# Gated linear attention, squared-ReLU MLP and gated per-layer embedding for one layer

A Trainium2 kernel in Tile, and a series of changes to it. Each change is traced through the code, then its result is given.

The kernel normalises 512 tokens of width 2048, runs four heads of gated linear attention, then a squared-ReLU MLP and a gated embedding. Operands are split into a rounded high part and a remainder, and most products are three TensorE matmuls accumulated in PSUM. The MLP forms seven products per pair of row blocks from precomputed sums, walks a `work` list of up groups and down slices, and defers each group's evacuation through `todo`. Almost all operands share 34 `spool` slots of 4 KiB per partition; weights pass through `raw`, `whi` and `wlo`, residuals through `ld` and `ld2`, and hidden values through DRAM tiles. Dependencies are tracked automatically, slots of a tag are given in the order of first writes, and `tc.keep_in_program_order` holds chosen instructions behind work written before them on the same engine.

## The inputs

The reference program's inputs, by name, type and shape:

~~~text
x: float32 [1, 512, 2048]
p: float32 [1, 1, 512, 256]
norm_mix: float32 [1, 2048]
norm_mlp: float32 [1, 2048]
norm_ple: float32 [1, 2048]
norm_final: float32 [2048]
w_up: float32 [1, 2048, 8192]
w_down: float32 [1, 8192, 2048]
w_ple_proj: float32 [1, 256, 2048]
w_ple_gate: float32 [1, 2048, 2048]
gla_w_in: float32 [1, 2048, 6160]
gla_w_gk2: float32 [1, 16, 1024]
gla_b_gk: float32 [1, 1024]
gla_gn: float32 [1, 512]
gla_w_out: float32 [1, 2048, 2048]
hgrn_lb_logits: float32 [1, 2048]
hgrn_w_in: float32 [0, 2048, 8192]
hgrn_gn: float32 [0, 128]
hgrn_w_out: float32 [0, 2048, 2048]
ssm_w_in: float32 [0, 2048, 10304]
ssm_conv_w: float32 [0, 4, 6144]
ssm_conv_b: float32 [0, 6144]
ssm_dt_bias: float32 [0, 64]
ssm_a_log: float32 [0, 64]
ssm_d: float32 [0, 64]
ssm_norm: float32 [0, 4096]
ssm_w_out: float32 [0, 4096, 2048]
~~~

## The kernel

This version passes the check below. Parts that the changes do not touch are left out, as marked.

~~~python
from contextlib import ExitStack
import numpy as np
import concourse.bass as bass
import concourse.tile as tile
from concourse import mybir
from concourse._compat import with_exitstack
F32 = mybir.dt.float32
F32R = mybir.dt.float32r
U8 = mybir.dt.uint8
I32 = mybir.dt.int32
AF = mybir.ActivationFunctionType
ALU = mybir.AluOpType
P = 128
T = 512
D = 2048
DFF = 8192
NK = D // P
NTT = T // P
H = 4
DK = 256
DV = 512
RANK = 16
PLE = 256
EPS = 1e-6
QUARTERS = (16, 4, 1)
REGIONS = ((0, 96), (96, 160), (160, 192))
NKP = NK // 2
HT = T // 2
NG = DFF // 256
SLICES = (3, 3, 3, 3, 4)
PLAIN = (0, 7)
_INS = [
    "x", "p", "norm_mix", "norm_mlp", "norm_ple", "norm_final", "w_up", "w_down",
    "w_ple_proj", "w_ple_gate", "gla_w_in", "gla_w_gk2", "gla_b_gk", "gla_gn", "gla_w_out",
]
def shape_constants():
    ident = np.eye(P, dtype=np.float32)
    restart = np.ones((P, T), np.float32)
    restart[:, ::P] = 0.0
    s = np.arange(P)[:, None]
    masks = []
    for h in QUARTERS:
        m = np.zeros((P, 2, 192), np.float32)
        for i, (a, b) in enumerate(REGIONS):
            blk = np.arange(b - a) // ((3 - i) * h)
            m[:, :, a:b] = ((s // (4 * h) == blk) & (s % (4 * h) // h == i))[:, None, :]
        masks.append(m.reshape(P, -1))
    masks.append(np.tile(np.eye(P, dtype=np.float32), (1, NTT)))
    return ident, restart, np.ascontiguousarray(np.concatenate(masks, axis=1))
@with_exitstack
def trunk_kernel(ctx, tc, a, out):
    nc = tc.nc
    const = ctx.enter_context(tc.tile_pool(name="const", bufs=1))
    wpool = ctx.enter_context(tc.tile_pool(name="wpool", bufs=1))
    spool = ctx.enter_context(tc.tile_pool(name="spool", bufs=34))
    small = ctx.enter_context(tc.tile_pool(name="small", bufs=8))
    scope = ExitStack()
    acon = scope.enter_context(tc.tile_pool(name="acon", bufs=1))
    apool = scope.enter_context(tc.tile_pool(name="apool", bufs=2))
    mm = ctx.enter_context(tc.tile_pool(name="mm", bufs=6, space=bass.MemoryType.PSUM))
    at = ctx.enter_context(tc.tile_pool(name="at", bufs=2, space=bass.MemoryType.PSUM))
    dram = ctx.enter_context(tc.tile_pool(name="dram", bufs=1, space=bass.MemoryType.DRAM))
    def slot(shape, name, dtype=F32):
        return spool.tile(shape, dtype, tag="s", name=name)
    def tiny(shape, name):
        return small.tile(shape, F32, tag="tiny", name=name)
    def bank(name):
        return mm.tile([P, 512], F32, tag="mm", name=name)
    def abank(name):
        return at.tile([P, 512], F32, tag="at", name=name)
    ident = const.tile([P, P], F32, name="ident")
    nc.sync.dma_start(ident, a["c_ident"])
    ones = const.tile([P, P], F32, name="ones")
    nc.vector.memset(ones, 1.0)
    VOFF = {}
    vcols = const.tile([P, 64], F32, name="vcols")
# ... lines 77 to 80 left out
    vrows = [const.tile([n, P], F32, name=f"vrows{b}") for b, n in enumerate((16, off - 16))]
# ... lines 82 to 85 left out
    def vec_columns(b):
        n, o = ((16, 0), (off - 16, 16))[b]
        ps = bank(f"ps_vec{b}")
        nc.tensor.transpose(out=ps[:, :n], in_=vrows[b], identity=ident[:n, :n])
        nc.vector.tensor_copy(vcols[:, o:o + n], ps[:, :n])
    def vec(n, k):
        return vcols[:, VOFF[n] + k:VOFF[n] + k + 1]
    restart = acon.tile([P, T], F32, name="restart")
    masks = acon.tile([P, 384 * len(QUARTERS) + T], U8, name="masks")
    att_diag = acon.tile([P, T], F32, name="att_diag")
# ... lines 96 to 98 left out
    xT_d = dram.tile([NK, P, T], F32, name="xT_d")
    gated_d = dram.tile([NK, P, T], F32, name="gated_d")
    h_d = dram.tile([NKP, P, 2, T], F32, name="h_d")
    z_d = dram.tile([NG, P, 2, T], F32, name="z_d")
    zd_d = dram.tile([NG, P, 4, HT], F32, name="zd_d")
    pp_d = dram.tile([NTT, P, D], F32, name="pp_d")
    wpool.tile([P, 2048], F32, tag="raw", name="raw_size", bufs=3)
    def wtile(shape, tag, name, dtype=F32):
        return wpool.tile(shape, dtype, tag=tag, name=name, bufs={"raw": 3, "whi": 4, "wlo": 4, "ld": 2}[tag])
    def load_w(src, shape, name):
        raw = wtile(shape, "raw", f"raw_{name}")
        nc.sync.dma_start(raw, src)
        hi = wtile(shape, "whi", f"whi_{name}", F32R)
        nc.scalar.copy(hi, raw)
        lo = wtile(shape, "wlo", f"wlo_{name}", F32R)
        nc.vector.tensor_tensor(out=lo, in0=raw, in1=hi.bitcast(F32), op=ALU.subtract)
        return hi, lo
    def w_rows(w, k0, nk, c0, nc_):
        return w[k0 * P:(k0 + nk) * P, c0:c0 + nc_].rearrange("(k p) c -> p k c", p=P)
    def mm3(ps, wa, wb, first, last):
        nc.tensor.matmul(ps, lhsT=wa[0], rhs=wb[0], start=first, stop=False)
        nc.tensor.matmul(ps, lhsT=wa[0], rhs=wb[1], start=False, stop=False)
        nc.tensor.matmul(ps, lhsT=wa[1], rhs=wb[0], start=False, stop=last)
    def hl(t):
        return t[:, 0, :], t[:, 1, :]
    def step(bg):
        if bg is not None:
            next(bg, None)
    def proj_a(w, k0, xs, c0, ncols, evac, bg=None, name="pa"):
        n = len(xs)
        for g in range(ncols // 256):
            pss = [bank(f"ps_{name}{g}_{i}") for i in range(2)]
            for k4 in range(n // 4):
                hi, lo = load_w(w_rows(w, k0 + 4 * k4, 4, c0 + 256 * g, 256), [P, 4, 256], f"{name}{g}_{k4}")
                for kk in range(4):
                    k = 4 * k4 + kk
                    for i in range(2):
                        s = slice(i * P, (i + 1) * P)
                        mm3(pss[i], (hi[:, kk, s], lo[:, kk, s]), hl(xs[k]), k == 0, k == n - 1)
                step(bg)
            for i in range(2):
                evac(2 * g + i, pss[i])
    def proj_b(w, xs, c0, evac, bg=None, name="pb"):
        n = len(xs)
        pss = [bank(f"ps_{name}_{t}") for t in range(NTT)]
# ... lines 144 to 154 left out
    def rstd_of(ssum, n, w, name):
        ms = tiny([P, w], f"ms_{name}")
        nc.vector.tensor_scalar(out=ms, in0=ssum, scalar1=1.0 / n, scalar2=EPS, op0=ALU.mult, op1=ALU.add)
        hb = small.tile([P, w], I32, tag="tiny", name=f"hb_{name}")
# ... lines 159 to 170 left out
    def token_sums(sq, name):
        ps = abank(f"ps_ts_{name}")
        for t in range(NTT):
            nc.tensor.matmul(ps[:, t:t + 1], lhsT=sq[:, t * P:(t + 1) * P], rhs=ones[:, :1], start=True, stop=True)
        return ps[:, :NTT]
    def bcast(r, dst, name):
        dg = slot([P, NTT, P], f"dg_{name}")
        nc.vector.tensor_tensor(
            out=dg, in0=ident.unsqueeze(1).broadcast_to([P, NTT, P]),
            in1=r.unsqueeze(2).broadcast_to([P, NTT, P]), op=ALU.mult)
        ps = abank(f"ps_bc_{name}")
        nc.tensor.matmul(ps, lhsT=ones, rhs=dg.rearrange("p a b -> p (a b)"), start=True, stop=True)
        nc.scalar.copy(dst, ps)
    x2 = a["x"].rearrange("o t d -> (o t) d")
    w_in = a["gla_w_in"].rearrange("o k c -> (o k) c")
    rb = const.tile([P, T], F32, name="rb")
    rtok = const.tile([P, NTT], F32, name="rtok")
    rinv = const.tile([P, NTT], F32, name="rinv")
    ssq = const.tile([P, 8, NTT], F32, name="ssq")
    X = [None] * NK
    def load(shape, name):
        return wtile(shape, "ld", name)
    xc = [None] * (NK // 2)
    def x_load(cc):
        xc[cc] = slot([P, NTT, 256], f"x_{cc}")
        tc.keep_in_program_order(
            nc.sync.dma_start(xc[cc], x2[:, cc * 256:(cc + 1) * 256].rearrange("(j p) c -> p j c", p=P)))
    def x_tile(k):
        ps = abank(f"ps_xT{k}")
        for j in range(NTT):
            nc.tensor.transpose(
                out=ps[:, j * P:(j + 1) * P], in_=xc[k // 2][:, j, (k % 2) * P:(k % 2 + 1) * P], identity=ident)
        if k == 0:
            vec_columns(0)
        xt = slot([P, 2, T], f"X_{k}", F32R)
        nc.scalar.activation(out=xt[:, 0, :], in_=ps, func=AF.Copy, scale=vec("norm_mix", k))
        nc.vector.scalar_tensor_tensor(
            out=xt[:, 1, :], in0=ps, scalar=vec("norm_mix", k), in1=xt[:, 0, :].bitcast(F32),
            op0=ALU.mult, op1=ALU.subtract)
        X[k] = xt
        raw = slot([P, T], f"xr_{k}")
        nc.vector.tensor_copy(raw, ps)
        nc.gpsimd.dma_start(xT_d[k], raw)
    def x_squares(cc):
        junk = slot([P, NTT, 256], f"xsq_{cc}")
        for j in range(NTT):
            nc.scalar.activation(
                out=junk[:, j, :], in_=xc[cc][:, j, :], func=AF.Square, accum_out=ssq[:, cc, j:j + 1])
    q = [None] * H
    k_ = [None] * H
    v = [None] * H
    og = [None] * H
    c_ = [None] * H
    def evac_q(h):
        q[h] = slot([P, 2, T], f"q_{h}")
        def f(i, ps):
            nc.vector.scalar_tensor_tensor(
                out=q[h][:, i, :], in0=ps, scalar=DK ** -0.5, in1=rb, op0=ALU.mult, op1=ALU.mult)
        return f
    def evac_k(h):
        k_[h] = slot([P, 2, T], f"k_{h}")
        def f(i, ps):
            nc.vector.tensor_tensor(out=k_[h][:, i, :], in0=ps, in1=rb, op=ALU.mult)
        return f
    LAG = 6
    ps_lr = bank("ps_lr")
    pss = [bank(f"ps_qk0_{i}") for i in range(4)]
    wqk = [None] * (NK // 4)
    def qk_weights(k4):
        wqk[k4] = [
            load_w(w_rows(w_in, 4 * k4, 4, 1024 * b, 256), [P, 4, 256], f"qk0_{b}_{k4}") for b in range(2)]
    def low_rank(k):
        wt = ws[k // 8][:, k % 8, :]
        if k:
            nc.tensor.matmul(ps_lr[:96, :], lhsT=wt[:, :96], rhs=X[k][:, 1, :], start=False, stop=False)
        nc.tensor.matmul(ps_lr, lhsT=wt, rhs=X[k][:, 0, :], start=k == 0, stop=k == NK - 1)
        if not k:
            nc.tensor.matmul(ps_lr[:96, :], lhsT=wt[:, :96], rhs=X[k][:, 1, :], start=False, stop=False)
    x_load(0)
    x_tile(0)
    lr_raw = slot([P, NK, RANK], "lr_raw")
    nc.scalar.dma_start(lr_raw, w_in[:, 6144:6160].rearrange("(k p) c -> p k c", p=P))
    qk_weights(0)
    x_tile(1)
    x_load(1)
    x_load(2)
    x_squares(0)
    ready = 2
    for k in range(NK):
        if k % 4 == 1 and k < NK - 3:
            qk_weights(k // 4 + 1)
        for i in range(4):
            hi, lo = wqk[k // 4][i // 2]
            s = slice((i % 2) * P, (i % 2 + 1) * P)
            mm3(pss[i], (hi[:, k % 4, s], lo[:, k % 4, s]), hl(X[k]), k == 0, k == NK - 1)
        if k == 0:
            vec_columns(1)
            ws = []
            for b in range(2):
                t = slot([P, NK // 2, P], f"lr_w{b}", F32R)
                nc.vector.memset(t.bitcast(F32), 0.0)
                nc.vector.tensor_copy(t, t.bitcast(F32))
                src = lr_raw[:, b * 8:(b + 1) * 8, :]
                for o in (0, 32, 64):
                    nc.scalar.copy(t[:, :, o:o + RANK], src)
                nc.vector.tensor_tensor(out=t[:, :, 96:96 + RANK], in0=src, in1=t[:, :, 0:RANK].bitcast(F32), op=ALU.subtract)
                ws.append(t)
        if k >= LAG:
            low_rank(k - LAG)
        for _ in range(2):
            if ready < NK:
                if ready % 2 == 0 and ready // 2 + 2 < NK // 2:
                    x_load(ready // 2 + 2)
                x_tile(ready)
                if ready % 2:
                    x_squares(ready // 2)
                ready += 1
        if k == 2:
            w2_raw = slot([P, 1024], "w2_raw")
            nc.gpsimd.memset(w2_raw, 0.0)
            for b in (0, 32, 64, 96):
                nc.gpsimd.dma_start(w2_raw[b:b + RANK, :], a["gla_w_gk2"].rearrange("o r c -> (o r) c"))
            W2 = slot([P, 1024], "W2", F32R)
            nc.scalar.copy(W2, w2_raw)
            nc.vector.tensor_tensor(out=W2[64:96, :], in0=w2_raw[64:96, :], in1=W2[64:96, :].bitcast(F32), op=ALU.subtract)
            nc.gpsimd.dma_start(restart, a["c_restart"])
            nc.gpsimd.memset(att_diag, 0.0)
            nm = a["c_masks"].shape[1]
            for o in range(0, nm, 1024):
                w = min(1024, nm - o)
                mf = slot([P, w], f"mask_f{o}")
                nc.gpsimd.dma_start(mf, a["c_masks"][:, o:o + w])
                nc.gpsimd.tensor_copy(masks[:, o:o + w], mf)
        if k == NK - 4:
            ssum = tiny([P, NTT], "ssum_x")
            nc.vector.tensor_reduce(out=ssum, in_=ssq.rearrange("p c j -> p j c"), axis=mybir.AxisListType.X, op=ALU.add)
            r = rstd_of(ssum, D, NTT, "x")
            nc.vector.tensor_copy(rtok, r)
            nc.vector.tensor_scalar(out=rinv, in0=ssum, scalar1=1.0 / D, scalar2=EPS, op0=ALU.mult, op1=ALU.add)
            nc.vector.tensor_tensor(out=rinv, in0=rinv, in1=rtok, op=ALU.mult)
            bcast(rtok, rb, "x")
    for k in range(NK - LAG, NK):
        low_rank(k)
    fq, fk = evac_q(0), evac_k(0)
    lrs = slot([P, T], "lrs")
    nc.vector.tensor_tensor(out=lrs, in0=ps_lr, in1=rb, op=ALU.mult)
    L = slot([P, T], "L", F32R)
    nc.scalar.copy(L, lrs)
    nc.vector.tensor_tensor(out=L[32:64, :], in0=lrs[32:64, :], in1=L[32:64, :].bitcast(F32), op=ALU.subtract)
    for i in range(2):
        fq(i, pss[i])
    for i in range(2):
        fk(i, pss[2 + i])
    def decay(h):
# ... lines 325 to 327 left out
        for d in range(2):
            f = 2 * h + d
            ps = bank(f"ps_z{h}_{d}")
            nc.tensor.matmul(ps, lhsT=W2[:, f * P:(f + 1) * P], rhs=L, start=True, stop=True)
            nc.scalar.activation(out=av[:, d, :], in_=ps, func=AF.Abs, bias=vec("gla_b_gk", f))
            nc.vector.tensor_scalar(
                out=mn[:, d, :], in0=ps, scalar1=vec("gla_b_gk", f), scalar2=0.0, op0=ALU.add, op1=ALU.min)
        yield
        nc.scalar.activation(out=av, in_=av, func=AF.Exp, scale=-1.0)
# ... lines 337 to 344 left out
    AH = [None] * 3
    def scores(h):
# ... lines 347 to 366 left out
        def put64():
            nc.vector.tensor_copy(
                att_diag.rearrange("p (j t) -> p j t", t=P)[:64, :, 64:],
                ps[:64, :256].rearrange("p (j t) -> p j t", t=64))
        def make(n):
# ... lines 372 to 383 left out
            qt = apool.tile([P, 2, NTT, 192], F32, tag="qt", name=f"qt_{h}_{n}")
            def region(i):
                a, b = REGIONS[i]
                return qt.rearrange("p d j x -> p (d j) x")[:, :, a:b].rearrange(
                    "p g (b f t) -> p g b f t", f=3 - i, t=n)
            def later(x, i):
                return x.rearrange("p d (g b f t) -> p (d g) b f t", g=NTT, f=4, t=n)[:, :, :, i + 1:, :]
# ... lines 391 to 398 left out
        def use(n, kt, qt):
            pss = [abank(f"ps_l{n}_{h}_{b}") for b in range(2)]
            for j in range(NTT):
                for d in range(2):
                    nc.tensor.matmul(
                        pss[j // 2][:, (j % 2) * 192:(j % 2 + 1) * 192], lhsT=kt[:, d, j * P:(j + 1) * P],
                        rhs=qt[:, d, j, :], start=d == 0, stop=d == 1)
            return pss
        def put(n, pss):
            m0 = 384 * QUARTERS.index(n)
            for b in range(2):
                for i, (x, y) in enumerate(REGIONS):
                    def cut(t):
                        return t.rearrange("p (g x) -> p g x", g=2)[:, :, x:y].rearrange(
                            "p g (b f t) -> p g b f t", f=3 - i, t=n)
                    nc.vector.copy_predicated(
                        out=att_diag[:, b * 256:(b + 1) * 256].rearrange(
                            "p (g b f t) -> p g b f t", g=2, f=4, t=n)[:, :, :, i + 1:, :],
                        mask=cut(masks[:, m0:m0 + 384]), data=cut(pss[b][:, :384]))
# ... lines 418 to 450 left out
        def off(dst, sj, t0, nt):
            for d in range(2):
                nc.tensor.matmul(
                    dst, lhsT=ek[:, d, sj * P:(sj + 1) * P], rhs=eq[:, d, t0 * P:(t0 + nt) * P],
                    start=d == 0, stop=d == 1)
# ... lines 456 to 477 left out
    G = [None] * H
    def evac_v(h):
        v[h] = [None] * NTT
        def f(t, ps):
            r = rtok[:, t:t + 1]
            if t == NTT - 1:
                vt = slot([P, DV], f"v_{h}_{t}")
                nc.scalar.activation(out=vt, in_=ps, func=AF.Copy, scale=r)
            else:
                vt = slot([P, 2, DV], f"v_{h}_{t}", F32R)
                nc.scalar.activation(out=vt[:, 0, :], in_=ps, func=AF.Copy, scale=r)
                nc.vector.scalar_tensor_tensor(
                    out=vt[:, 1, :], in0=ps, scalar=r, in1=vt[:, 0, :].bitcast(F32), op0=ALU.mult, op1=ALU.subtract)
            v[h][t] = vt
        return f
    def evac_og(h):
        G[h] = [slot([P, 2, T], f"og_{h}_{b}") for b in range(2)]
        def f(i, ps):
            g = G[h][i // 2]
            nc.vector.tensor_tensor(out=g[:, i % 2, :], in0=ps, in1=rb, op=ALU.mult)
            if i % 2:
                sg = slot([P, 2, T], f"sg_{h}_{i // 2}")
                nc.scalar.activation(out=sg, in_=g, func=AF.Sigmoid)
                for b in range(2):
                    nc.vector.scalar_tensor_tensor(
                        out=g[:, b, :], in0=sg[:, b, :], scalar=vec("gla_gn", i - 1 + b), in1=g[:, b, :],
                        op0=ALU.mult, op1=ALU.mult)
        return f
    GH = [None] * NK
    def load_gated(i):
        t = slot([P, 2, T], f"GH_{i}", F32R)
        nc.gpsimd.dma_start(t[:, 1, :].bitcast(F32), gated_d[i])
        split_gated(i, t[:, 1, :].bitcast(F32), t)
    def split_gated(i, src, t=None):
        if t is None:
            t = slot([P, 2, T], f"GH_{i}", F32R)
        nc.scalar.copy(t[:, 0, :], src)
        nc.vector.tensor_tensor(out=t[:, 1, :], in0=src, in1=t[:, 0, :].bitcast(F32), op=ALU.subtract)
        GH[i] = t
    def outputs(h):
        acc = slot([P, T], f"oacc_{h}")
        ys = [slot([P, 2, T], f"y_{h}_{b}") for b in range(2)]
        for i in range(4):
            ps = bank(f"ps_o{h}_{i}")
            s = slice(i * P, (i + 1) * P)
            for j in range(3):
                mm3(ps[:, j * P:], (v[h][j][:, 0, s], v[h][j][:, 1, s]), hl(AH[j]), j == 0, False)
            nc.tensor.matmul(ps[:, 3 * P:], lhsT=v[h][3][:, s], rhs=att_diag[:, 3 * P:], start=False, stop=True)
            if i == 0:
                nc.scalar.activation(out=acc, in_=ps, func=AF.Square)
            else:
                sq = slot([P, T], f"osq_{h}_{i}")
                nc.scalar.activation(out=sq, in_=ps, func=AF.Square)
# ... lines 531 to 546 left out
    def chain(*gens):
        for g in gens:
            if g is not None:
                yield from g
    def drain(g):
        for _ in g:
            pass
    for h in range(H):
        if h:
            bg = chain(outputs(h - 1), decay(h))
            proj_a(w_in, 0, X, 256 * h, 256, evac_q(h), bg, f"q{h}_")
            proj_a(w_in, 0, X, 1024 + 256 * h, 256, evac_k(h), bg, f"k{h}_")
            drain(bg)
            bg = scores(h)
        else:
            bg = chain(decay(h), scores(h))
        proj_b(w_in, X, 2048 + 512 * h, evac_v(h), bg, f"v{h}")
        proj_a(w_in, 0, X, 4096 + 512 * h, 512, evac_og(h), bg, f"og{h}_")
        drain(bg)
    bg = outputs(H - 1)
    for i in range(12):
        load_gated(i)
        step(bg)
    drain(bg)
    scope.close()
    mpool = ctx.enter_context(tc.tile_pool(name="mpool", bufs=1))
    def temp(name):
        return mpool.tile([P, T], F32, tag="d", name=name)
    def wide(name):
        return mpool.tile([P, 8, HT], F32, tag="w", name=name)
    acc2 = mpool.tile([P, T], F32, tag="acc2", name="acc2")
    def load2(shape, name):
        return mpool.tile(shape, F32, tag="ld2", name=name)
    def add_squares(src, name, first):
        if first:
            nc.scalar.activation(out=acc2, in_=src, func=AF.Square)
        else:
            sq = temp(f"sq_{name}")
            nc.scalar.activation(out=sq, in_=src, func=AF.Square)
            nc.vector.tensor_tensor(out=acc2, in0=acc2, in1=sq, op=ALU.add)
    S3, S1, R2, R4, A11, A12, A22 = range(7)
    spare = {}
    def operand_slots(kp, name):
        sums_ = [slot([P, 4, HT], f"{name}S{p}_{kp}", F32R) for p in range(2)]
        if kp % 2 == 0:
            b_ = [slot([P, 4, HT], f"{name}A{p}_{kp}", F32R) for p in range(2)]
            spare[name] = b_
            runs = [[(0, 3, b_[p][:, 0:3, :])] for p in range(2)]
# ... lines 595 to 602 left out
        return sums_, runs, [(where[0][o], where[1][o]) for o in range(7)]
    def operands(kp, u, d, name):
        sums_, runs, ops = operand_slots(kp, name)
        ub = u.rearrange("p k (h t) -> p (k h) t", h=2)
        nc.vector.tensor_tensor(out=d[:, 0:2, :], in0=ub[:, 0:2, :], in1=ub[:, 1:4:2, :], op=ALU.subtract)
        nc.vector.tensor_tensor(out=d[:, 2, :], in0=ub[:, 0, :], in1=d[:, 1, :], op=ALU.subtract)
        nc.vector.tensor_tensor(out=d[:, 3, :], in0=ub[:, 2, :], in1=d[:, 2, :], op=ALU.subtract)
        nc.scalar.copy(sums_[0], d)
        nc.vector.tensor_tensor(out=sums_[1], in0=d, in1=sums_[0].bitcast(F32), op=ALU.subtract)
        for (o, n, hi), (_, _, lo) in zip(*runs):
            for first, m, blk in ((0, 1, 0), (1, 1, 2), (2, 1, 3)) if n < 3 else ((0, 1, 0), (1, 2, 2)):
                if not o <= first < o + n:
                    continue
                src = ub[:, blk:blk + m, :]
                f = first - o
                nc.scalar.copy(hi[:, f:f + m, :], src)
                nc.vector.tensor_tensor(
                    out=lo[:, f:f + m, :], in0=src, in1=hi[:, f:f + m, :].bitcast(F32), op=ALU.subtract)
        return ops
# ... lines 622 to 624 left out
    PRODUCTS = ((A11, B11), (R2, T2), (S3, T3), (S1, T1), (A12, B21), (R4, B22), (A22, T4))
    BANK = ((0, 0), (0, 1), (1, 0), (1, 1), (2, 0), (2, 1), (3, 0))
    def chunk_sums(w, k4, g, name):
        raw = wtile([P, 2, 8, P], "raw", f"raw_{name}")
        rows = raw.rearrange("p q (k b n) c -> p (q k) b (n c)", k=2, b=2)
        nc.sync.dma_start(rows[:, :, 0, :], w_rows(w, 4 * k4, 4, 256 * g, 256))
        tc.keep_in_program_order(nc.vector.tensor_tensor(
            out=raw[:, :, 2:4, :], in0=raw[:, :, 1:5:3, :], in1=raw[:, :, 0:1, :].broadcast_to([P, 2, 2, P]),
            op=ALU.add))
        nc.vector.tensor_tensor(out=raw[:, :, 6, :], in0=raw[:, :, 2, :], in1=raw[:, :, 4, :], op=ALU.add)
        nc.vector.tensor_tensor(out=raw[:, :, 7, :], in0=raw[:, :, 6, :], in1=raw[:, :, 5, :], op=ALU.add)
        return raw
    work = []
    for g in range(NG):
        for k4 in range(NK // 4):
            work.append((0, g, k4, k4 == 0, k4 == NK // 4 - 1))
    c0 = 0
    for s_, nc_ in enumerate(SLICES):
        for g in range(NKP) if s_ else (0, 7, 1, 2, 3, 4, 5, 6):
            for j in range(nc_):
                work.append((1 + s_, g, c0 + j, j == 0, j == nc_ - 1))
        c0 += nc_
    def raw_of(n):
        if n >= len(work):
            return None
        stage, g, k4, _, _ = work[n]
        if stage == 0:
            return chunk_sums(w_up, k4, g, f"up{g}_{k4}")
        if g not in PLAIN:
            return chunk_sums(w_dn, k4, g, f"dn{g}_{k4}")
    late = {}
    XOPS = [None] * NKP
    first_raw = []
    def scale_out(i, h):
        nc.vector.scalar_tensor_tensor(
            out=late["u"][:, i % 2, :], in0=h, scalar=vec("norm_mlp", i), in1=rb, op0=ALU.mult, op1=ALU.mult)
    def evac_out(i, ps):
        kp = i // 2
        if i % 2 == 0:
            late["x"] = (load2 if kp == 5 else load)([P, 2, T], f"xres_{kp}")
            nc.gpsimd.dma_start(late["x"], xT_d[i:i + 2].rearrange("k p t -> p k t"))
            if kp in (5, 6):
                late["u"] = late["x"]
            else:
                late["w"] = wide(f"u_{kp}")
                late["u"] = late["w"][:, 0:4, :].rearrange("p (a h) t -> p a (h t)", a=2)
            late[kp] = late["u"]
        h = late["x"][:, i % 2, :]
        nc.vector.tensor_tensor(out=h, in0=ps, in1=h, op=ALU.add)
        add_squares(h, f"mlp_{i}", i == 0)
        if kp not in (5, 6):
            scale_out(i, h)
        if i % 2:
            nc.gpsimd.dma_start(h_d[kp], late["x"])
            if kp in (5, 6):
                for j in range(2):
                    scale_out(i - 1 + j, late["x"][:, j, :])
            if i == 13:
                first_raw.append(raw_of(0))
            if kp < 5:
                XOPS[kp] = operands(kp, late["u"], late["w"][:, 4:8, :], "X")
    w_out = a["gla_w_out"].rearrange("o k c -> (o k) c")
    proj_a(w_out, 0, GH, 0, D, evac_out, None, "wo")
    F2 = []
    g2 = mpool.tile([P, T], F32, tag="g2", name="g2")
    def rest_of_scale():
        ssum = token_sums(acc2, "mlp")
        ms = tiny([P, NTT], "ms2")
        nc.vector.tensor_scalar(out=ms, in0=ssum, scalar1=1.0 / D, scalar2=EPS, op0=ALU.mult, op1=ALU.add)
        r = rstd_of(ssum, D, NTT, "mlp")
        f = tiny([P, NTT], "f")
        nc.vector.tensor_tensor(out=f, in0=r, in1=rinv, op=ALU.mult)
        ft = tiny([P, NTT], "ft")
        nc.vector.tensor_tensor(out=ft, in0=f, in1=f, op=ALU.mult)
        F2.append(mpool.tile([P, T], F32, tag="acc2", name="f2"))
        bcast(ft, F2[0], "f2")
        gi_ = tiny([P, NTT], "gi")
        nc.vector.tensor_tensor(out=gi_, in0=ms, in1=r, op=ALU.mult)
        nc.vector.tensor_tensor(out=gi_, in0=gi_, in1=rtok, op=ALU.mult)
        gt = tiny([P, NTT], "gt")
        nc.vector.tensor_tensor(out=gt, in0=gi_, in1=gi_, op=ALU.mult)
        bcast(gt, g2, "g2")
    def group_banks(g, name):
        out_ = []
        for b in range(4):
            pool, tag = (at, "at") if g % 2 and b > 1 else (mm, "mm")
            out_.append(pool.tile([P, 2, HT], F32, tag=tag, name=f"ps_{name}_{b}"))
        return out_
    def chunk(ps, raw, k4, xops, first, last, name):
        for q_ in range(2):
            hi = wtile([P, 8, P], "whi", f"whi_{name}_{q_}", F32R)
            nc.scalar.copy(hi[:, 1:8, :], raw[:, q_, 1:8, :])
            lo = wtile([P, 8, P], "wlo", f"wlo_{name}_{q_}", F32R)
            nc.vector.tensor_tensor(
                out=lo[:, 1:8, :], in0=raw[:, q_, 1:8, :], in1=hi[:, 1:8, :].bitcast(F32), op=ALU.subtract)
            for n, (xa, wb) in enumerate(PRODUCTS):
                b, half = BANK[n]
                xh, xl = xops[2 * k4 + q_][xa]
                dst = ps[b][:, half, :]
                nc.tensor.matmul(
                    dst, lhsT=hi[:, wb, :], rhs=xh, start=first and q_ == 0 and half == 0, stop=False)
                nc.tensor.matmul(dst, lhsT=hi[:, wb, :], rhs=xl, start=False, stop=False)
                nc.tensor.matmul(
                    dst, lhsT=lo[:, wb, :], rhs=xh, start=False, stop=last and q_ == 1 and (b == 3 or half == 1))
    def combine(ps, name):
        e = wide(f"e_{name}")
        nc.scalar.copy(e[:, 4, :], ps[0][:, 0, :])
        nc.vector.tensor_tensor(out=e[:, 7, :], in0=ps[0][:, 1, :], in1=e[:, 4, :], op=ALU.subtract)
        nc.vector.tensor_tensor(out=e[:, 6, :], in0=e[:, 7, :], in1=ps[1][:, 0, :], op=ALU.subtract)
        nc.vector.tensor_tensor(
            out=e[:, 3:6:2, :], in0=ps[1][:, 1:2, :].broadcast_to([P, 2, HT]), in1=e[:, 6:8, :], op=ALU.add)
        nc.vector.tensor_tensor(out=e[:, 0:3:2, :], in0=ps[2], in1=e[:, 4:6, :], op=ALU.add)
        nc.vector.tensor_tensor(out=e[:, 1, :], in0=ps[3][:, 0, :], in1=e[:, 6, :], op=ALU.subtract)
        return e, e[:, 0:4, :].rearrange("p (f h) t -> p f (h t)", f=2)
    def hidden(g, ps):
        e, z = combine(ps, f"up{g}")
        nc.scalar.activation(out=z, in_=z, func=AF.Relu)
        nc.scalar.activation(out=z, in_=z, func=AF.Square)
        for f in range(2):
            nc.gpsimd.dma_start(z_d[g, :, f, :], z[:, 1 - f, :])
        return e
    def hidden_sums(g, e):
        for o, x, y in ((4, 2, 3), (5, 3, 1), (6, 2, 5), (7, 0, 6)):
            nc.vector.tensor_tensor(out=e[:, o, :], in0=e[:, x, :], in1=e[:, y, :], op=ALU.subtract)
        nc.gpsimd.dma_start(zd_d[g], e[:, 4:8, :])
    def residual_in(s_, g):
        hs = (load2 if g % 3 == 2 else load)([P, 2, T], f"h_{s_}_{g}")
        nc.gpsimd.dma_start(hs, h_d[g])
        if s_ == 0:
            nc.vector.tensor_tensor(out=hs, in0=hs, in1=g2.unsqueeze(1).broadcast_to([P, 2, T]), op=ALU.mult)
        return hs
    def residual_out(s_, g, hs):
        if s_ == len(SLICES) - 1:
            nc.vector.tensor_tensor(out=hs, in0=hs, in1=F2[0].unsqueeze(1).broadcast_to([P, 2, T]), op=ALU.mult)
        nc.gpsimd.dma_start(h_d[g], hs)
    def add_slice(s_, g, ps):
        _, z = combine(ps, f"dn{s_}_{g}")
        hs = residual_in(s_, g)
        for f in range(2):
            nc.vector.tensor_tensor(out=hs[:, f, :], in0=hs[:, f, :], in1=z[:, 1 - f, :], op=ALU.add)
        residual_out(s_, g, hs)
    ZOPS = [None] * NG
    ZH = [None] * (2 * NG)
    def split(src, kp, name):
        h, l = (slot([P, 4, HT], f"Z{name}{n}_{kp}", F32R) for n in ("h", "l"))
        nc.gpsimd.dma_start(l.bitcast(F32), src)
        nc.scalar.copy(h, l.bitcast(F32))
        nc.vector.tensor_tensor(out=l, in0=l.bitcast(F32), in1=h.bitcast(F32), op=ALU.subtract)
        return h, l
    def plain_chunk(ps, k4, g, first, last, name):
        hi, lo = load_w(w_rows(w_dn, 4 * k4, 4, 256 * g, 256), [P, 4, 256], name)
        for kk in range(4):
            for i in range(2):
                s = slice(i * P, (i + 1) * P)
                mm3(ps[i], (hi[:, kk, s], lo[:, kk, s]), ZH[4 * k4 + kk], first and kk == 0, last and kk == 3)
    def add_plain(s_, g, ps):
        hs = residual_in(s_, g)
        for i in range(2):
            nc.vector.tensor_tensor(out=hs[:, i, :], in0=hs[:, i, :], in1=ps[i], op=ALU.add)
        residual_out(s_, g, hs)
    built = [0, 0]
    def build_to(n):
        while built[0] < min(n, NG // 2):
            for kp in (2 * built[0], 2 * built[0] + 1):
                u = split(z_d[kp].rearrange("p k (h t) -> p (k h) t", h=2), kp, "u")
                ZOPS[kp] = [None] * 4 + [(u[0][:, o, :], u[1][:, o, :]) for o in (0, 2, 3)]
                for k in range(2):
                    ZH[2 * kp + k] = [t[:, 2 * k:2 * k + 2, :].rearrange("p h t -> p (h t)") for t in u]
            built[0] += 1
    def build_sums_to(n):
        while built[1] < min(n, NG // 2):
            for kp in (2 * built[1], 2 * built[1] + 1):
                d = split(zd_d[kp], kp, "d")
                ZOPS[kp][:4] = [(d[0][:, o, :], d[1][:, o, :]) for o in range(4)]
            built[1] += 1
    todo = []
    def flush():
        while todo:
            todo.pop(0)()
    w_pp = a["w_ple_proj"].rearrange("o k c -> (o k) c")
    PT = []
    def embedding():
        p_raw = slot([P, NTT, PLE], "p_raw")
        nc.gpsimd.dma_start(p_raw, a["p"].rearrange("l o (j p) c -> p (l o j) c", p=P))
        for k in range(PLE // P):
            ps = bank(f"ps_pT{k}")
            for j in range(NTT):
                nc.tensor.transpose(
                    out=ps[:, j * P:(j + 1) * P], in_=p_raw[:, j, k * P:(k + 1) * P], identity=ident)
            t = slot([P, 2, T], f"PT_{k}", F32R)
            nc.scalar.copy(t[:, 0, :], ps)
            nc.vector.tensor_tensor(out=t[:, 1, :], in0=ps, in1=t[:, 0, :].bitcast(F32), op=ALU.subtract)
            PT.append(t)
    def project_embedding(gi):
        hi, lo = load_w(w_rows(w_pp, 0, 2, 512 * gi, 512), [P, 2, 512], f"wp{gi}")
        for t2 in range(NTT // 2):
            o = (load2 if (2 * gi + t2) % 3 == 2 else load)([P, 2, 512], f"pp_{gi}_{t2}")
            for t in range(2):
                ts_ = slice((2 * t2 + t) * P, (2 * t2 + t + 1) * P)
                ps = bank(f"ps_ple{gi}_{t2}_{t}")
                for k in range(2):
                    mm3(ps, (PT[k][:, 0, ts_], PT[k][:, 1, ts_]), (hi[:, k, :], lo[:, k, :]), k == 0, k == 1)
                nc.scalar.copy(o[:, t, :], ps)
            nc.scalar.dma_start(
                pp_d[2 * t2:2 * t2 + 2, :, 512 * gi:512 * gi + 512].rearrange("t p c -> p t c"), o)
    raw_next = first_raw[0]
    ps = None
    for n, (stage, g, k4, first, last) in enumerate(work):
        raw, raw_next = raw_next, raw_of(n + 1)
        s_ = stage - 1
        if stage == 0:
            name = f"up{g}"
            if first:
                ps = group_banks(g, name)
            if g == 0 and k4:
                XOPS[4 + k4] = operands(4 + k4, late[4 + k4], late["w"][:, 4:8, :], "X")
            chunk(ps, raw, k4, XOPS, first, last, f"{name}_{k4}")
            if g == 0 and k4 == 2:
                rest_of_scale()
        else:
            end = sum(SLICES[:stage])
            if g == 0:
                build_to(k4 + 1)
            if g == 1:
                build_sums_to(k4 + 1)
            name = f"d{s_}_{g}"
            if g in PLAIN:
                if first:
                    ps = [bank(f"ps_{name}_{i}") for i in range(2)]
                plain_chunk(ps, k4, g, first, last, f"{name}_{k4}")
                if s_ == 0 and g == 0:
                    flush()
                    build_to(min(k4 + 2, end))
                if s_ == 0 and g == 7:
                    build_sums_to(k4 + 1)
            else:
                if first:
                    ps = group_banks(g % 2 == 0, name)
                chunk(ps, raw, k4, ZOPS, first, last, f"{name}_{k4}")
            if last and end < NG // 2:
                if g == 1 and not s_:
                    embedding()
                if g == 2 and SLICES[s_] == 3:
                    build_to(end + 2)
                if g == 6:
                    build_to(end + 3)
                if g == (7 if s_ else 6):
                    project_embedding(s_)
                    build_sums_to(end + 1)
        if todo and not first:
            todo.pop(0)()
        if last:
            if stage == 0:
                ze = []
                todo.append(lambda g=g, ps=ps, ze=ze: ze.append(hidden(g, ps)))
                todo.append(lambda g=g, ze=ze: hidden_sums(g, *ze))
            else:
                todo.append(lambda s_=s_, g=g, ps=ps: (add_plain if g in PLAIN else add_slice)(s_, g, ps))
    flush()
    turn = [0]
    def temp(name):
        turn[0] += 1
        return mpool.tile([P, T], F32, tag="d", name=name) if turn[0] % 2 else mpool.tile([P, T], F32, tag="w", name=name)
    U = [None] * NK
    h1 = [None] * NKP
    r3 = const.tile([P, NTT], F32, name="r3")
    acc2 = mpool.tile([P, T], F32, tag="acc2", name="acc3")
    def h_of(i):
        return h1[i // 2][:, i % 2, :]
    def residual(kp):
        h1[kp] = slot([P, 2, T], f"hf_{kp}")
        nc.gpsimd.dma_start(h1[kp], h_d[kp])
        for i in (2 * kp, 2 * kp + 1):
            t = slot([P, 2, T], f"U_{i}", F32R)
            nc.scalar.activation(out=t[:, 0, :], in_=h_of(i), func=AF.Copy, scale=vec("norm_ple", i))
# ... lines 900 to 915 left out
    ssf = const.tile([P, NTT, 5], F32, name="ssf")
    GROUPS = ((0, 512), (512, 512), (1024, 512), (1536, 256), (1792, 256))
    def embed(t, gi):
        c0, w = GROUPS[gi]
        ts_ = slice(t * P, (t + 1) * P)
        pp = load([P, w], f"ppr{t}_{gi}")
        tc.keep_in_program_order(nc.gpsimd.dma_start(pp, pp_d[t, :, c0:c0 + w]))
        ph = abank(f"ps_h{t}_{gi}")
        for j in range(w // P):
            nc.tensor.transpose(out=ph[:, j * P:(j + 1) * P], in_=h_of(c0 // P + j)[:, ts_], identity=ident)
        return pp, ph[:, :w]
    def finish(t, gi, psg, pp, ph):
        c0, w = GROUPS[gi]
        sg = temp(f"gate{t}_{gi}")
        nc.scalar.activation(out=sg[:, :w], in_=psg[:, :w], func=AF.Sigmoid, scale=r3[:, t:t + 1])
        nc.vector.tensor_tensor(out=sg[:, :w], in0=sg[:, :w], in1=pp, op=ALU.mult)
        d = hn[t][c0 // 1024][:, c0 % 1024:c0 % 1024 + w]
        nc.vector.tensor_tensor(out=d, in0=sg[:, :w], in1=ph, op=ALU.add)
        nc.scalar.activation(out=sg[:, :w], in_=d, func=AF.Square, accum_out=ssf[:, t, gi:gi + 1])
        nc.vector.tensor_tensor(out=d, in0=d, in1=nf[c0 // 1024][:, c0 % 1024:c0 % 1024 + w], op=ALU.mult)
# ... lines 936 to 974 left out
def kernel(**inputs):
# ... lines 976 to 980 left out
    def give(name, arr):
        arr = np.ascontiguousarray(arr)
        arrays[f"in_{name}"] = arr
        aps[name] = nc.dram_tensor(
            f"in_{name}", arr.shape, mybir.dt.from_np(arr.dtype), kind="ExternalInput").ap()
# ... lines 986 to 989 left out
    out = nc.dram_tensor("out_0", (T, D), F32, kind="ExternalOutput").ap()
# ... lines 991 to 995 left out
~~~

## The check

Each version is built for the chip and then run in the instruction-level simulator with its race detector on. The run must end, and the outputs must be finite and agree with the reference within bounds. A version can fail by a data race (a PSUM bank conflict among them), a semaphore race, a deadlock, NaN or inf, wrong values, a read of memory that it has not written, or a refusal by the build. The simulator fills memory that was never written with NaN and refuses most reads of bytes that still belong to an earlier tile. Tile gives a tile its slot at its first write; tiles of one tag take their slots in the order in which the code first writes them, while other ready work may be reordered; a deadlock over slots is found when the kernel is built.

## Change 1, to the kernel above

This one passes the check and is taken as given; some later changes start from it.

~~~diff
--- before.py
+++ after.py
@@ -27,7 +27,7 @@
 NKP = NK // 2
 HT = T // 2
 NG = DFF // 256
-SLICES = (3, 3, 3, 3, 4)
+SLICES = (4, 3, 3, 3, 3)
 PLAIN = (0, 7)
 _INS = [
     "x", "p", "norm_mix", "norm_mlp", "norm_ple", "norm_final", "w_up", "w_down",
@@ -193,8 +193,7 @@
     xc = [None] * (NK // 2)
     def x_load(cc):
         xc[cc] = slot([P, NTT, 256], f"x_{cc}")
-        tc.keep_in_program_order(
-            nc.sync.dma_start(xc[cc], x2[:, cc * 256:(cc + 1) * 256].rearrange("(j p) c -> p j c", p=P)))
+        nc.sync.dma_start(xc[cc], x2[:, cc * 256:(cc + 1) * 256].rearrange("(j p) c -> p j c", p=P))
     def x_tile(k):
         ps = abank(f"ps_xT{k}")
         for j in range(NTT):
@@ -232,7 +231,6 @@
         def f(i, ps):
             nc.vector.tensor_tensor(out=k_[h][:, i, :], in0=ps, in1=rb, op=ALU.mult)
         return f
-    LAG = 6
     ps_lr = bank("ps_lr")
     pss = [bank(f"ps_qk0_{i}") for i in range(4)]
     wqk = [None] * (NK // 4)
@@ -248,8 +246,6 @@
             nc.tensor.matmul(ps_lr[:96, :], lhsT=wt[:, :96], rhs=X[k][:, 1, :], start=False, stop=False)
     x_load(0)
     x_tile(0)
-    lr_raw = slot([P, NK, RANK], "lr_raw")
-    nc.scalar.dma_start(lr_raw, w_in[:, 6144:6160].rearrange("(k p) c -> p k c", p=P))
     qk_weights(0)
     x_tile(1)
     x_load(1)
@@ -265,6 +261,8 @@
             mm3(pss[i], (hi[:, k % 4, s], lo[:, k % 4, s]), hl(X[k]), k == 0, k == NK - 1)
         if k == 0:
             vec_columns(1)
+            lr_raw = slot([P, NK, RANK], "lr_raw")
+            nc.scalar.dma_start(lr_raw, w_in[:, 6144:6160].rearrange("(k p) c -> p k c", p=P))
             ws = []
             for b in range(2):
                 t = slot([P, NK // 2, P], f"lr_w{b}", F32R)
@@ -275,8 +273,8 @@
                     nc.scalar.copy(t[:, :, o:o + RANK], src)
                 nc.vector.tensor_tensor(out=t[:, :, 96:96 + RANK], in0=src, in1=t[:, :, 0:RANK].bitcast(F32), op=ALU.subtract)
                 ws.append(t)
-        if k >= LAG:
-            low_rank(k - LAG)
+        if k > 1:
+            low_rank(k - 2)
         for _ in range(2):
             if ready < NK:
                 if ready % 2 == 0 and ready // 2 + 2 < NK // 2:
@@ -309,8 +307,8 @@
             nc.vector.tensor_scalar(out=rinv, in0=ssum, scalar1=1.0 / D, scalar2=EPS, op0=ALU.mult, op1=ALU.add)
             nc.vector.tensor_tensor(out=rinv, in0=rinv, in1=rtok, op=ALU.mult)
             bcast(rtok, rb, "x")
-    for k in range(NK - LAG, NK):
-        low_rank(k)
+    low_rank(NK - 2)
+    low_rank(NK - 1)
     fq, fk = evac_q(0), evac_k(0)
     lrs = slot([P, T], "lrs")
     nc.vector.tensor_tensor(out=lrs, in0=ps_lr, in1=rb, op=ALU.mult)
@@ -505,12 +503,11 @@
         return f
     GH = [None] * NK
     def load_gated(i):
+        raw = slot([P, T], f"gr_{i}")
+        nc.gpsimd.dma_start(raw, gated_d[i])
+        split_gated(i, raw)
+    def split_gated(i, src):
         t = slot([P, 2, T], f"GH_{i}", F32R)
-        nc.gpsimd.dma_start(t[:, 1, :].bitcast(F32), gated_d[i])
-        split_gated(i, t[:, 1, :].bitcast(F32), t)
-    def split_gated(i, src, t=None):
-        if t is None:
-            t = slot([P, 2, T], f"GH_{i}", F32R)
         nc.scalar.copy(t[:, 0, :], src)
         nc.vector.tensor_tensor(out=t[:, 1, :], in0=src, in1=t[:, 0, :].bitcast(F32), op=ALU.subtract)
         GH[i] = t
@@ -640,7 +637,7 @@
             work.append((0, g, k4, k4 == 0, k4 == NK // 4 - 1))
     c0 = 0
     for s_, nc_ in enumerate(SLICES):
-        for g in range(NKP) if s_ else (0, 7, 1, 2, 3, 4, 5, 6):
+        for g in range(NKP):
             for j in range(nc_):
                 work.append((1 + s_, g, c0 + j, j == 0, j == nc_ - 1))
         c0 += nc_
@@ -685,6 +682,8 @@
                 XOPS[kp] = operands(kp, late["u"], late["w"][:, 4:8, :], "X")
     w_out = a["gla_w_out"].rearrange("o k c -> (o k) c")
     proj_a(w_out, 0, GH, 0, D, evac_out, None, "wo")
+    for kp in (5, 6, 7):
+        XOPS[kp] = operands(kp, late[kp], late["w"][:, 4:8, :], "X")
     F2 = []
     g2 = mpool.tile([P, T], F32, tag="g2", name="g2")
     def rest_of_scale():
@@ -836,11 +835,11 @@
             name = f"up{g}"
             if first:
                 ps = group_banks(g, name)
-            if g == 0 and k4:
-                XOPS[4 + k4] = operands(4 + k4, late[4 + k4], late["w"][:, 4:8, :], "X")
             chunk(ps, raw, k4, XOPS, first, last, f"{name}_{k4}")
             if g == 0 and k4 == 2:
                 rest_of_scale()
+            if g == NG - 1 and k4 == 0:
+                embedding()
         else:
             end = sum(SLICES[:stage])
             if g == 0:
@@ -855,21 +854,18 @@
                 if s_ == 0 and g == 0:
                     flush()
                     build_to(min(k4 + 2, end))
-                if s_ == 0 and g == 7:
+                    project_embedding(k4)
                     build_sums_to(k4 + 1)
             else:
                 if first:
                     ps = group_banks(g % 2 == 0, name)
                 chunk(ps, raw, k4, ZOPS, first, last, f"{name}_{k4}")
             if last and end < NG // 2:
-                if g == 1 and not s_:
-                    embedding()
                 if g == 2 and SLICES[s_] == 3:
                     build_to(end + 2)
                 if g == 6:
                     build_to(end + 3)
-                if g == (7 if s_ else 6):
-                    project_embedding(s_)
+                if g == 7:
                     build_sums_to(end + 1)
         if todo and not first:
             todo.pop(0)()
~~~

## Change 2, on top of change 1

~~~diff
--- before.py
+++ after.py
@@ -28,7 +28,7 @@
 HT = T // 2
 NG = DFF // 256
 SLICES = (4, 3, 3, 3, 3)
-PLAIN = (0, 7)
+PLAIN = (0, 3, 7)
 _INS = [
     "x", "p", "norm_mix", "norm_mlp", "norm_ple", "norm_final", "w_up", "w_down",
     "w_ple_proj", "w_ple_gate", "gla_w_in", "gla_w_gk2", "gla_b_gk", "gla_gn", "gla_w_out",
@@ -858,7 +858,7 @@
                     build_sums_to(k4 + 1)
             else:
                 if first:
-                    ps = group_banks(g % 2 == 0, name)
+                    ps = group_banks(g not in (1, 5), name)
                 chunk(ps, raw, k4, ZOPS, first, last, f"{name}_{k4}")
             if last and end < NG // 2:
                 if g == 2 and SLICES[s_] == 3:
~~~

The change adds column group 3 to `PLAIN` and makes `group_banks` draw all four banks from `mm`, within a slice, only for groups 1 and 5. Two things are to be checked: whether consecutive groups' demands on `mm` and `at` can be met as each `ps` is evacuated, and whether `raw_of`, `plain_chunk` and `add_plain` agree that group 3 uses unsummed weights with `ZH`.

`mm` has 6 banks and `at` has 2. In a slice, plain groups 0, 3 and 7 take 2 of `mm`; groups 1 and 5 take 4 of `mm`; groups 2, 4 and 6 take 2 of each. Neighbours from 0 to 7 and round to 0 therefore need 6, 6, 4, 4, 6, 6, 4 and 4 of `mm`. A group's evacuation is appended to `todo` on its last chunk and popped on the second chunk of the following group, so it is written before the group after that asks for banks. Users of `at` are at least two groups apart. Both pools suffice.

For a down slice `raw_of` returns sums only under `if g not in PLAIN`, the loop branches on `if g in PLAIN`, and the deferred lambda picks `add_plain if g in PLAIN`. All three read the one tuple, so group 3 has no summed `raw`. `plain_chunk` loads its own rows with `load_w` and multiplies them by `ZH[4 * k4 + kk]`, views of the `u` tiles that group 7 also reads and that are thus live at group 3. `add_plain` adds `ps[i]` to `hs[:, i, :]`, the column half that `s` selected.

Verdict: it passes the check.

Result: the version passed the check.

## Change 3, on top of change 2

~~~diff
--- before.py
+++ after.py
@@ -741,13 +741,11 @@
         nc.scalar.activation(out=z, in_=z, func=AF.Square)
         for f in range(2):
             nc.gpsimd.dma_start(z_d[g, :, f, :], z[:, 1 - f, :])
-        return e
-    def hidden_sums(g, e):
         for o, x, y in ((4, 2, 3), (5, 3, 1), (6, 2, 5), (7, 0, 6)):
             nc.vector.tensor_tensor(out=e[:, o, :], in0=e[:, x, :], in1=e[:, y, :], op=ALU.subtract)
         nc.gpsimd.dma_start(zd_d[g], e[:, 4:8, :])
     def residual_in(s_, g):
-        hs = (load2 if g % 3 == 2 else load)([P, 2, T], f"h_{s_}_{g}")
+        hs = load([P, 2, T], f"h_{s_}_{g}")
         nc.gpsimd.dma_start(hs, h_d[g])
         if s_ == 0:
             nc.vector.tensor_tensor(out=hs, in0=hs, in1=g2.unsqueeze(1).broadcast_to([P, 2, T]), op=ALU.mult)
@@ -765,10 +763,11 @@
     ZOPS = [None] * NG
     ZH = [None] * (2 * NG)
     def split(src, kp, name):
+        x = (load if (kp % 2) ^ (name == "u") else load2)([P, 4, HT], f"z{name}_{kp}")
+        nc.gpsimd.dma_start(x, src)
         h, l = (slot([P, 4, HT], f"Z{name}{n}_{kp}", F32R) for n in ("h", "l"))
-        nc.gpsimd.dma_start(l.bitcast(F32), src)
-        nc.scalar.copy(h, l.bitcast(F32))
-        nc.vector.tensor_tensor(out=l, in0=l.bitcast(F32), in1=h.bitcast(F32), op=ALU.subtract)
+        nc.scalar.copy(h, x)
+        nc.vector.tensor_tensor(out=l, in0=x, in1=h.bitcast(F32), op=ALU.subtract)
         return h, l
     def plain_chunk(ps, k4, g, first, last, name):
         hi, lo = load_w(w_rows(w_dn, 4 * k4, 4, 256 * g, 256), [P, 4, 256], name)
@@ -816,16 +815,14 @@
             PT.append(t)
     def project_embedding(gi):
         hi, lo = load_w(w_rows(w_pp, 0, 2, 512 * gi, 512), [P, 2, 512], f"wp{gi}")
-        for t2 in range(NTT // 2):
-            o = (load2 if (2 * gi + t2) % 3 == 2 else load)([P, 2, 512], f"pp_{gi}_{t2}")
-            for t in range(2):
-                ts_ = slice((2 * t2 + t) * P, (2 * t2 + t + 1) * P)
-                ps = bank(f"ps_ple{gi}_{t2}_{t}")
-                for k in range(2):
-                    mm3(ps, (PT[k][:, 0, ts_], PT[k][:, 1, ts_]), (hi[:, k, :], lo[:, k, :]), k == 0, k == 1)
-                nc.scalar.copy(o[:, t, :], ps)
-            nc.scalar.dma_start(
-                pp_d[2 * t2:2 * t2 + 2, :, 512 * gi:512 * gi + 512].rearrange("t p c -> p t c"), o)
+        o = wide(f"pp_{gi}").rearrange("p (a b) t -> p a (b t)", b=2)
+        for t in range(NTT):
+            ts_ = slice(t * P, (t + 1) * P)
+            ps = bank(f"ps_ple{gi}_{t}")
+            for k in range(2):
+                mm3(ps, (PT[k][:, 0, ts_], PT[k][:, 1, ts_]), (hi[:, k, :], lo[:, k, :]), k == 0, k == 1)
+            nc.scalar.copy(o[:, t, :], ps)
+        nc.scalar.dma_start(pp_d[:, :, 512 * gi:512 * gi + 512].rearrange("t p c -> p t c"), o)
     raw_next = first_raw[0]
     ps = None
     for n, (stage, g, k4, first, last) in enumerate(work):
@@ -852,28 +849,21 @@
                     ps = [bank(f"ps_{name}_{i}") for i in range(2)]
                 plain_chunk(ps, k4, g, first, last, f"{name}_{k4}")
                 if s_ == 0 and g == 0:
-                    flush()
-                    build_to(min(k4 + 2, end))
+                    build_to(k4 + 2)
                     project_embedding(k4)
                     build_sums_to(k4 + 1)
             else:
                 if first:
                     ps = group_banks(g not in (1, 5), name)
                 chunk(ps, raw, k4, ZOPS, first, last, f"{name}_{k4}")
-            if last and end < NG // 2:
-                if g == 2 and SLICES[s_] == 3:
-                    build_to(end + 2)
-                if g == 6:
-                    build_to(end + 3)
-                if g == 7:
-                    build_sums_to(end + 1)
+            if g == 2 and last and 8 * (SLICES[s_] + 1) <= 34:
+                build_to(end + 1)
+                build_sums_to(end + 1)
         if todo and not first:
-            todo.pop(0)()
+            flush()
         if last:
             if stage == 0:
-                ze = []
-                todo.append(lambda g=g, ps=ps, ze=ze: ze.append(hidden(g, ps)))
-                todo.append(lambda g=g, ze=ze: hidden_sums(g, *ze))
+                todo.append(lambda g=g, ps=ps: hidden(g, ps))
             else:
                 todo.append(lambda s_=s_, g=g, ps=ps: (add_plain if g in PLAIN else add_slice)(s_, g, ps))
     flush()
~~~

The change merges `hidden_sums` into `hidden`, restages `split` and `project_embedding`, shortens the build-ahead, and calls `build_to(k4 + 2)` without a cap at `end`. Two things are to be checked: whether `wide` tiles of `project_embedding` and the deferred `hidden` can follow each other in tag `w`, and whether the first slice's `ZOPS` operands, `PT` and anything built beyond `end` fit in the 34 `spool` slots.

`project_embedding(0)` writes `pp_0` in tag `w` before the last up group's `hidden` is flushed at the second chunk of group 0; the order is `pp_0`, `pp_1`, that `e`, `pp_2`, `pp_3`. Each `pp` is freed by its DMA into `pp_d`, and the `e` by its DMAs into `z_d` and `zd_d`. None needs a later `w` tile, so the tag moves on.

At `k4` 3 of group 0, 16 `u` slots, 12 `d` slots (kp 0 to 5) and 2 of `PT` are held. `build_to(k4 + 2)` is `build_to(5)` while `end` is 4: kp 8 and 9 take 4, making 34. `project_embedding(3)` then returns the 2 of `PT`, and `build_sums_to(4)` gives them to kp 6. The `d` tiles of kp 7 get none.

Group 1's second raw sum is written later, and `tc.keep_in_program_order` holds its vector add behind the subtract of kp 7's `split`. Its three last raw tiles fill tag `raw`, so groups 2 to 7 cannot follow. The first releases come in group 6, and kp 8 and 9 are read only in the next slice. No slot returns, and the build deadlocks.

Verdict: it deadlocks.

Result: the version deadlocked.

~~~text
DeadlockException: Deadlock detected!
Tile raw_dn2_0_14120 (needed by I-14121, InstDMACopy from kernel.py::627) is waiting for a slot of tag 'raw' of pool 'wpool' (bufs=3); all of that tag's slots are held by raw_dn1_1_13945, raw_dn1_2_14004, raw_dn1_3_14065.
Tile h_0_2_14476 (needed by I-14477, InstDMACopy from kernel.py::749) is waiting for a slot of tag 'ld' of pool 'wpool' (bufs=2); all of that tag's slots are held by h_0_1_14296, zd_7_13939.
[cut]
~~~

## Change 4, on top of change 1

~~~diff
--- before.py
+++ after.py
@@ -27,7 +27,7 @@
 NKP = NK // 2
 HT = T // 2
 NG = DFF // 256
-SLICES = (4, 3, 3, 3, 3)
+SLICES = (3, 3, 3, 3, 4)
 PLAIN = (0, 7)
 _INS = [
     "x", "p", "norm_mix", "norm_mlp", "norm_ple", "norm_final", "w_up", "w_down",
@@ -193,7 +193,8 @@
     xc = [None] * (NK // 2)
     def x_load(cc):
         xc[cc] = slot([P, NTT, 256], f"x_{cc}")
-        nc.sync.dma_start(xc[cc], x2[:, cc * 256:(cc + 1) * 256].rearrange("(j p) c -> p j c", p=P))
+        tc.keep_in_program_order(
+            nc.sync.dma_start(xc[cc], x2[:, cc * 256:(cc + 1) * 256].rearrange("(j p) c -> p j c", p=P)))
     def x_tile(k):
         ps = abank(f"ps_xT{k}")
         for j in range(NTT):
~~~

The change sets `SLICES` to `(3, 3, 3, 3, 4)` and puts the `x_load` transfer under `tc.keep_in_program_order`. Two things are to be checked: whether the ordered `x_load` transfers can each obtain a `spool` slot without waiting on later work, and whether the `project_embedding(k4)` calls in the first slice write every column block of `pp_d` that `embed` reads.

`x_load(7)`, the last ordered transfer, is issued at `ready` 10 in trip `k == 4`. Before it `qk_weights(0)` and `qk_weights(1)` put four `raw` loads on the sync engine, and each is freed by its own copy and subtract. In `spool`, `X_0` to `X_9`, the two `lr_w` tiles, `W2`, `x_5` and `x_6` must outlive it: 15 slots. The `xr`, `xsq`, `lr_raw`, `w2_raw`, mask and earlier `x` tiles have their last users earlier in the code. With its own slot that makes 16 of 34, so no `x_load` waits on later work.

`pp_d` is written only by `project_embedding(gi)`, columns `512 * gi` to `512 * gi + 511`. Its one call, `project_embedding(k4)`, stands under `if s_ == 0 and g == 0:`. With `SLICES = (3, 3, 3, 3, 4)` the first slice has `k4` 0, 1 and 2, so columns 0 to 1535 are written and 1536 to 2047 never are.

`GROUPS` ends with `(1536, 256), (1792, 256)`, and `embed` loads `pp_d[t, :, c0:c0 + w]` for them. Those bytes hold the simulator's NaN fill.

Verdict: it produces NaN or inf.

Result: the version produced NaN or inf.

~~~text
NonfiniteError: pp_d_111 has 32768 nan elements, 100%
~~~

## Change 5, to the kernel above

~~~diff
--- before.py
+++ after.py
@@ -275,8 +275,8 @@
                     nc.scalar.copy(t[:, :, o:o + RANK], src)
                 nc.vector.tensor_tensor(out=t[:, :, 96:96 + RANK], in0=src, in1=t[:, :, 0:RANK].bitcast(F32), op=ALU.subtract)
                 ws.append(t)
-        if k >= LAG:
-            low_rank(k - LAG)
+        if k > 1:
+            low_rank(k - 2)
         for _ in range(2):
             if ready < NK:
                 if ready % 2 == 0 and ready // 2 + 2 < NK // 2:
@@ -309,8 +309,8 @@
             nc.vector.tensor_scalar(out=rinv, in0=ssum, scalar1=1.0 / D, scalar2=EPS, op0=ALU.mult, op1=ALU.add)
             nc.vector.tensor_tensor(out=rinv, in0=rinv, in1=rtok, op=ALU.mult)
             bcast(rtok, rb, "x")
-    for k in range(NK - LAG, NK):
-        low_rank(k)
+    low_rank(NK - 2)
+    low_rank(NK - 1)
     fq, fk = evac_q(0), evac_k(0)
     lrs = slot([P, T], "lrs")
     nc.vector.tensor_tensor(out=lrs, in0=ps_lr, in1=rb, op=ALU.mult)
~~~

The change runs `low_rank` two steps behind the main loop over `k` instead of `LAG` steps, with the last two calls after the loop. Two things are to be checked: whether `low_rank` runs exactly once for each `k`, in an order that keeps the `start` and `stop` flags on `ps_lr` right, and whether `ws` and `X[k]` can be written before the earlier `low_rank` matmuls without a cyclic wait.

`if k > 1` calls `low_rank(k - 2)` for `k` 2 to 15, which covers 0 to 13; the two calls after the loop add 14 and 15. That is sixteen calls in ascending order. For 0 the full 128-row matmul carries `start` and is written first; for every other `k` the 96-row matmul precedes the full one, so the matmul with `stop` is the last into `ps_lr`.

`ws` is built in trip 0, when at most 11 `spool` tiles have been written: three `x`, two `X`, two `xr`, one `xsq`, `lr_raw` and the two `lr_w`. None of 34 is waited for. At the start of trip `k`, `X` is written up to `2 * k + 1` or to its last tile, past `k - 2`. `ps_lr` takes its bank at trip 2, beside the four of `pss`, 5 of 6 in `mm`. Neither `ws` nor `X[k]` needs anything from `ps_lr`, so no wait runs backwards.

Verdict: it passes the check.

Result: the version passed the check.

## Change 6, on top of change 1

~~~diff
--- before.py
+++ after.py
@@ -28,7 +28,7 @@
 HT = T // 2
 NG = DFF // 256
 SLICES = (4, 3, 3, 3, 3)
-PLAIN = (0, 7)
+PLAIN = (0,)
 _INS = [
     "x", "p", "norm_mix", "norm_mlp", "norm_ple", "norm_final", "w_up", "w_down",
     "w_ple_proj", "w_ple_gate", "gla_w_in", "gla_w_gk2", "gla_b_gk", "gla_gn", "gla_w_out",
@@ -231,6 +231,7 @@
         def f(i, ps):
             nc.vector.tensor_tensor(out=k_[h][:, i, :], in0=ps, in1=rb, op=ALU.mult)
         return f
+    LAG = 6
     ps_lr = bank("ps_lr")
     pss = [bank(f"ps_qk0_{i}") for i in range(4)]
     wqk = [None] * (NK // 4)
@@ -246,6 +247,8 @@
             nc.tensor.matmul(ps_lr[:96, :], lhsT=wt[:, :96], rhs=X[k][:, 1, :], start=False, stop=False)
     x_load(0)
     x_tile(0)
+    lr_raw = slot([P, NK, RANK], "lr_raw")
+    nc.scalar.dma_start(lr_raw, w_in[:, 6144:6160].rearrange("(k p) c -> p k c", p=P))
     qk_weights(0)
     x_tile(1)
     x_load(1)
@@ -261,8 +264,6 @@
             mm3(pss[i], (hi[:, k % 4, s], lo[:, k % 4, s]), hl(X[k]), k == 0, k == NK - 1)
         if k == 0:
             vec_columns(1)
-            lr_raw = slot([P, NK, RANK], "lr_raw")
-            nc.scalar.dma_start(lr_raw, w_in[:, 6144:6160].rearrange("(k p) c -> p k c", p=P))
             ws = []
             for b in range(2):
                 t = slot([P, NK // 2, P], f"lr_w{b}", F32R)
~~~

The change removes group 7 from `PLAIN`, allocates and loads `lr_raw` before `qk_weights(0)`, and defines `LAG` without using it. Two things are to be checked: whether the earlier place of `lr_raw` in the `spool` order still lets every following slot be obtained, and whether the `ZOPS` sums that group 7 reads stay live while `build_to(end + 3)` requests slots after group 6.

`lr_raw` is now first written after `x_0`, `X_0` and `xr_0`. Up to the `ws` tiles of trip 0 the code writes 11 `spool` tiles, and `lr_raw` has its last readers in that trip. With 34 slots, nothing there waits. `LAG` is read nowhere.

Before group 7 of the first slice, kp 0 to 7 hold 16 `u` and 16 `d` tiles. Group 7 is no longer in `PLAIN`, so its `chunk` reads all 32 and group 6 releases none; the 2 slots of `PT` are free. `build_to(end + 3)` is `build_to(7)`: kp 8 to 13, 12 slots. It gets those 2 and the 8 that group 7's first chunk returns from kp 0 and 1, so 10 reach kp 12 and kp 13 waits.

`raw_of` writes the second chunk's sums after this build, and `tc.keep_in_program_order` keeps their first vector add behind kp 13's subtract. The subtract needs a slot of kp 2 or 3, only the second chunk finishes with those, and it needs the sums. Each waits for the next, and the build deadlocks over `spool`.

Verdict: it deadlocks.

Result: the version deadlocked.

~~~text
DeadlockException: Deadlock detected!
Tile h_1_5_16781 (needed by I-16782, InstDMACopy from kernel.py::752) is waiting for a slot of tag 'ld2' of pool 'mpool' (bufs=1); all of that tag's slots are held by h_1_2_16238.
Tile raw_d1_0_4_15614 (needed by I-15615, InstDMACopy from kernel.py::110) is waiting for a slot of tag 'raw' of pool 'wpool' (bufs=3); all of that tag's slots are held by raw_dn7_1_15370, raw_dn7_2_15429, raw_dn7_3_15497.
Tile h_1_1_16037 (needed by I-16038, InstDMACopy from kernel.py::752) is waiting for a slot of tag 'ld' of pool 'wpool' (bufs=2); all of that tag's slots are held by h_0_7_15681, h_1_0_15846.
[cut]
~~~
